# A change to a kernel

A Trainium2 kernel in raw Bass. Each change is traced through the code before it is run; then its result is given, and at the end why.

## The inputs

From the reference program:

~~~python
D_MODEL = 1024
BATCH = 1
SEQ = 512
DEPTH = 2
DEC_BATCH = 8
DEC_SEQ = 1
PAST_LEN = 1024
PAGE_SIZE = 128
N_MIXERS = 2
N_CONV_LAYERS = (DEPTH + 1) // 2
N_ATTN_LAYERS = DEPTH // 2
SC_WIDTH = 3
GROUPS = ((128, 1), (512, 4), (2048, 16))
N_GROUPS = len(GROUPS)
H_SLOT = 8
HEAD_DIM = 64
ATTN_WIDTH = H_SLOT * HEAD_DIM
QKV_WIDTH = N_GROUPS * 3 * ATTN_WIDTH
N_BUCKETS = 32
MAX_DISTANCE = 2048
QB = 128
D_FF = 2816
FFN_CONV_WIDTH = 3
EPS = 1e-6
SCALE = HEAD_DIM ** -0.5
NEG = -1e30
kernel_name = 'hybrid_shortconv_dilated_swa_convffn_step'
_drawn_inputs = setup_inputs
def setup_inputs(seed: int = 0) -> dict:
    key = jax.random.key(seed)
    ks = jax.random.split(key, 24)
    def nrm(k, shape, scale):
        return scale * jax.random.normal(k, shape, jnp.float32)
    buf = [min(win, PAST_LEN) for win, _ in GROUPS]
    return {
        'x_prompt': nrm(ks[0], (BATCH, SEQ, D_MODEL), 1.0),
        'x_sample': nrm(ks[1], (DEC_BATCH, DEC_SEQ, D_MODEL), 1.0),
        'state_sc_conv': nrm(ks[2], (N_CONV_LAYERS, DEC_BATCH, SC_WIDTH - 1, D_MODEL), 1.0),
        'cache_kv_d1': nrm(ks[3], (N_ATTN_LAYERS, DEC_BATCH, buf[0], 2, H_SLOT, HEAD_DIM), 1.0),
        'cache_kv_d4': nrm(ks[4], (N_ATTN_LAYERS, DEC_BATCH, buf[1], 2, H_SLOT, HEAD_DIM), 1.0),
        'cache_kv_d16': nrm(ks[5], (N_ATTN_LAYERS, DEC_BATCH, buf[2], 2, H_SLOT, HEAD_DIM), 1.0),
        'state_ffn_conv': nrm(ks[6], (DEPTH, DEC_BATCH, FFN_CONV_WIDTH - 1, D_FF), 1.0),
        'norm_mix': 1.0 + nrm(ks[7], (DEPTH, D_MODEL), 0.02),
        'norm_ffn': 1.0 + nrm(ks[8], (DEPTH, D_MODEL), 0.02),
        'sc_w_in': nrm(ks[9], (N_CONV_LAYERS, D_MODEL, 3 * D_MODEL), D_MODEL ** -0.5),
        'sc_conv_w': nrm(ks[10], (N_CONV_LAYERS, SC_WIDTH, D_MODEL), SC_WIDTH ** -0.5),
        'sc_w_out': nrm(ks[11], (N_CONV_LAYERS, D_MODEL, D_MODEL), D_MODEL ** -0.5),
        'attn_w_qkv': nrm(ks[12], (N_ATTN_LAYERS, D_MODEL, QKV_WIDTH), D_MODEL ** -0.5),
        'attn_q_norm': 1.0 + nrm(ks[13], (N_ATTN_LAYERS, HEAD_DIM), 0.02),
        'attn_k_norm': 1.0 + nrm(ks[14], (N_ATTN_LAYERS, HEAD_DIM), 0.02),
        'attn_w_out': nrm(ks[15], (N_ATTN_LAYERS, ATTN_WIDTH, D_MODEL), ATTN_WIDTH ** -0.5),
        'rel_bias': nrm(ks[16], (N_BUCKETS, N_GROUPS * H_SLOT), 0.5),
        'ffn_w_gate': nrm(ks[17], (DEPTH, D_MODEL, D_FF), D_MODEL ** -0.5),
        'ffn_w_up': nrm(ks[18], (DEPTH, D_MODEL, D_FF), D_MODEL ** -0.5),
        'ffn_conv_w': nrm(ks[19], (DEPTH, FFN_CONV_WIDTH, D_FF), FFN_CONV_WIDTH ** -0.5),
        'ffn_conv_b': nrm(ks[20], (DEPTH, D_FF), 0.02),
        'ffn_w_down': nrm(ks[21], (DEPTH, D_FF, D_MODEL), D_FF ** -0.5),
    }
def setup_inputs(seed=0):
    import zlib
    import numpy as np
    out = dict(_drawn_inputs(seed))
    spreads = {}
    factors = {'attn_q_norm': 8.0, 'attn_k_norm': 4.128, 'ffn_conv_b': 5.049}
    for name, (base, spread) in spreads.items():
        noise = np.random.default_rng([zlib.crc32(name.encode()), seed]).standard_normal(out[name].shape)
        drawn = base * np.exp(spread * noise) if base else spread * noise
        out[name] = __import__('jax').numpy.asarray(drawn.astype(out[name].dtype))
    for name, factor in factors.items():
        out[name] = (out[name] * factor).astype(out[name].dtype)
    return out
~~~

## The kernel

This version passes the check below. Parts that the changes do not touch are left out, as marked.

~~~python
import math
from contextlib import ExitStack
import numpy as np
import concourse.bass as bass
from concourse import mybir
F32 = mybir.dt.float32
F32R = mybir.dt.float32r
ALU = mybir.AluOpType
ACT = mybir.ActivationFunctionType
AX_X = mybir.AxisListType.X
P = 128
D = 1024
DK = D // P
SEQ = 512
NS = 8
HALF = 260
HP = SEQ // 2
HS = NS // 2
FF = 2816
FK = FF // P
H = 8
DH = 64
AW = H * DH
NP_ = AW // P
NG = 3
GROUPS = ((128, 1), (512, 4), (2048, 16))
# ... lines 27 to 29 left out
SCOL = (0, NBACK[0], NBACK[0] + NBACK[1])
NEW = (2, 0, 1)
SK = (P, P, NBACK[2] + NG)
NSC = sum(NBACK) + NG
NB = 32
# ... lines 35 to 38 left out
NCLS = 4
CW = SEQ + 2 + 3 * NS
CO = CW - 2
T0W = SEQ + NCLS - 1
TBW = T0W + 2 * P
V0 = 1024
VW = V0 + 512
PC_MIX, PC_FFN, PC_SCW = 0, 2 * DK, 4 * DK
PC_L = (7 * DK, 7 * DK + 4 * FK)
NPC = 7 * DK + 8 * FK
# ... lines 49 to 56 left out
    for g, off, n, top in ((0, 0, V0, SEQ - 1), (1, V0, 256, P - 1), (2, V0 + 256, 256, P - 1)):
        step = (1, 1, NCLS)[g]
# ... lines 59 to 79 left out
    def chunk(self, it, c):
        return it * self.per_body + (self.chunk0 + c)
    def tile(self, it, t):
        return it * self.tiles_per_body + (self.tile0 + t)
# ... lines 84 to 86 left out
    def end(self):
        return (self.chunk0 + self.per_body * self.iters, self.tile0 + self.tiles_per_body * self.iters,
                [a + b * self.iters for a, b in zip(self.loads0, self.slot_per_body)])
class Chain:
    def __init__(self, eng, sem):
        self.eng, self.sem, self.base = eng, sem, 0
        self.it, self.per, self.local = 0, 0, 0
    def begin(self, it=0, per=0):
        self.it, self.per, self.local = it, per, 0
    def after(self, ins):
        ins.then_inc(self.sem, 1)
        self.local += 1
        self.eng.wait_ge(self.sem, self.it * self.per + (self.base + self.local))
    def end(self, iters=1):
        assert iters == 1 or self.local == self.per, (self.local, self.per)
        self.base += self.local * iters
def build(nc, x_prompt, x_sample, state_sc, cache1, cache4, cache16, state_ffn, norm_mix, norm_ffn, sc_w_in,
# ... lines 104 to 109 left out
    bias_vec = nc.dram_tensor("bias_vec", (H, VW), F32, kind="Internal").ap()
    new_kv = nc.dram_tensor("new_kv", (NS, NG, 2, AW), F32, kind="Internal").ap()
    new_q = nc.dram_tensor("new_q", (NS, NG, AW), F32, kind="Internal").ap()
    bias_tab = nc.dram_tensor("bias_tab", (H, P, TBW), F32, kind="Internal").ap()
    with ExitStack() as ctx:
        def sb(name, shape, dt=F32):
            return ctx.enter_context(nc.sbuf_tensor(name, shape, dt))
        def sem(name):
            return ctx.enter_context(nc.semaphore(name))
        x = sb("x", [P, DK, 2, HALF])
        with ExitStack() as same:
            hh = same.enter_context(nc.sbuf_tensor("hh", [P, DK, 2, HALF], F32R))
            hl = same.enter_context(nc.sbuf_tensor("hl", [P, DK, 2, HALF], F32R))
# ... lines 123 to 126 left out
        wh = [sb(f"wh{s}", [P, DK, P], F32R) for s in range(2)]
        wl = [sb(f"wl{s}", [P, DK, P], F32R) for s in range(2)]
        u = sb("u", [P, CW])
        cv = sb("cv", [P, CO])
        sv = sb("sv", [P, CO])
        sq = sv[:, 0:2 * HALF].rearrange("p (h n) -> p h n", h=2)
        y32 = sb("y32", [P, 2, HALF])
        t1 = sb("t1", [P, 2, HALF])
        params = sb("params", [P, NPC])
        hist_sc = sb("hist_sc", [P, 16, DK])
        hist_ffn = sb("hist_ffn", [P, 2, 16, FK])
        newh = sb("newh", [P, 18 * FK])
        newh_tok = sb("newh_tok", [P, 4 * P])
# ... lines 140 to 142 left out
        gq = sb("gq", [P, 2])
        small = sb("small", [P, 8])
        ACTB = 2 * FK * 2 * HALF
        with ExitStack() as same:
            yh_r = same.enter_context(nc.sbuf_tensor("yh", [P, FK, 2, HALF], F32R))[:]
            yl_r = same.enter_context(nc.sbuf_tensor("yl", [P, FK, 2, HALF], F32R))[:]
# ... lines 149 to 172 left out
        rb = sb("rb", [NB + 1, NG * H])
        pt_last = sb("pt_last", [P, 2 * P])
        acc = ctx.enter_context(nc.psum_tensor("acc", [P, 2, 2, 512], F32))
        M = ctx.enter_context(nc.psum_tensor("M", [P, 2, 512], F32))
        N = ctx.enter_context(nc.psum_tensor("N", [P, 2, 512], F32))
        chunk_loaded = [sem(f"chunk_loaded{s}") for s in range(4)]
        hi_done = sem("hi_done")
        split_done = sem("split_done")
        chunk_used = sem("chunk_used")
# ... lines 182 to 188 stand in the diff
        pool_set = sem("pool_set")
        setup_t = sem("setup_t")
        params_ready = sem("params_ready")
        gain_ready = sem("gain_ready")
        xt_ready = sem("xt_ready")
        x_ready = sem("x_ready")
        h_ready = sem("h_ready")
        sq_ready = sem("sq_ready")
        hl_ready = sem("hl_ready")
        ssq_ready = sem("ssq_ready")
        ms_ready = sem("ms_ready")
        r_ready = sem("r_ready")
        u_ready = sem("u_ready")
        c0_ready = sem("c0_ready")
        rows_kept = sem("rows_kept")
        conv_done = sem("conv_done")
        silu_ready = sem("silu_ready")
        y_ready = sem("y_ready")
        yh_ready = sem("yh_ready")
        yl_ready = sem("yl_ready")
        rows_t = sem("rows_t")
        rows_tok = sem("rows_tok")
        vec_mm = sem("vec_mm")
        vec_sb = sem("vec_sb")
        vec_out = sem("vec_out")
        tab_out = sem("tab_out")
# ... lines 215 to 254 left out
        out_done = sem("out_done")
# ... lines 256 to 261 left out
        S_IN, S_OUT, S_GU0, S_DN0, S_QKV, S_WO, S_GU1, S_DN1 = stages
# ... lines 263 to 280 left out
        W = NS * H
# ... lines 282 to 287 left out
        xin = big[:, 0:4 * D].rearrange("p (t n) -> p t n", t=4)
        xs_in = big[0:NS, 4 * D:5 * D]
        rows = big[:, 5 * D:5 * D + 10 * P].rearrange("p (t n) -> p t n", t=10)
        hotb = big[0:NB + 1, 5 * D + 10 * P:5 * D + 10 * P + VW]
        vec_sb_t = big[0:H, 8 * D:8 * D + VW]
        ytok = big[:, 0:4 * D].rearrange("p (s n) -> p s n", s=4)
        xs_c = big[:, 4 * D:4 * D + DK * NS].rearrange("p (k n) -> p k n", k=DK)
        ys_tok = big[0:NS, 5 * D:6 * D]
        block = ctx.enter_context(nc.Block())
        @block.sync
        def _(sp):
            def load(st, it, c, w, k0, k1, col):
                g = st.chunk(it, c)
                sp.wait_ge(split_done, g + (4 if c == 0 and (st is S_QKV or (st is S_WO and it == 0)) else 1))
# ... lines 302 to 319 stand in the diff
            ffn(0, S_GU0, S_DN0)
            w = kmajor(w_qkv[0])
            with sp.Fori(0, NP_) as it:
                for c in range(9):
                    load(S_QKV, it, c, w, 0, DK, it * P + c * AW)
            wo = kmajor(attn_w_out[0])
            for c in range(4):
                load(S_WO, 0, c, wo, 0, NP_, c * P)
            def cache_load(b, kv, dst, done):
                for g in range(NG):
                    src = caches[g][0, b].rearrange("(n s) k h d -> n s k (h d)", s=GROUPS[g][1])[:, 0, kv, :]
                    sp.dma_start(dst[0:NBACK[g], g, :], src).then_inc(done, 16)
                sp.dma_start(dst[NBACK[2]:SK[2], 2, :], new_kv[b, :, kv, :]).then_inc(done, 16)
            sp.wait_ge(samp_rows, 16 * 3)
# ... lines 334 to 355 left out
        def _(pool):
# ... lines 357 to 370 left out
            with pool.Fori(0, NS) as b:
                n = 0
                for g, rows, pieces, desc in plan:
                    for i in range(pieces):
                        pool.wait_ge(chunk_used, b * 24 + (8 + 5 * n))
                        n += 1
                        lo = i * rows * row
# ... lines 378 to 391 left out
        def prompt(a):
            return a[:, :, 0:HP]
        def sample(a):
            return a[:, :, HP:HALF]
        u_prompt = u[:, 2:2 + SEQ].rearrange("p (h n) -> p h n", h=2)
        u_rows = u[:, 2 + SEQ:CW].rearrange("p (b w) -> p b w", w=3)
        u_new = u_rows[:, :, 2].rearrange("p (h n) -> p h n", h=2)
        def conv_rows(a):
            return a[:, SEQ + 2:CO:3].rearrange("p (h n) -> p h n", h=2)
        def conv_prompt(a):
            return a[:, 0:SEQ].rearrange("p (h n) -> p h n", h=2)
        UNITS = [(hh_, c) for hh_ in range(2) for c in range(NCLS)]
        OUT_ALL = 16 * (2 + 2 * 5 + NG + 5)
        YOFF = (0, NP_ + 1)
# ... lines 406 to 435 stand in the diff
                nc.scalar.activation(wh[c % 2][:, 0:k], wraw[:, c % 4, 0:k], ACT.Copy).then_inc(hi_done, 1)
            def step(st, it, c, last=False):
                g = st.chunk(it, c)
                act.wait_ge(chunk_used, g + 1)
                if last and c >= st.per_body - 2:
                    return
                for di, cc in ahead(st, c):
                    split_hi(st, it + di, cc)
            def gained(norm, m, n):
                act.wait_ge(x_ready, n + 1)
                c = GAIN[norm]
                act.wait_ge(ssq_ready, n + 1)
                nc.scalar.activation(hh[:, bass.ds(m, 1)], x[:, bass.ds(m, 1)], ACT.Copy,
                                     scale=params[:, bass.ds(m + c, 1)]).then_inc(h_ready, 1)
                nc.scalar.activation(sq, x[:, bass.ds(m, 1)].rearrange("p o h n -> p (o h) n"),
                                     ACT.Square).then_inc(sq_ready, 1)
            def rms(norm):
                act.wait_ge(ms_ready, 2 * norm + 2)
                ch.after(nc.scalar.activation(r[:], r[:], ACT.Ln))
                nc.scalar.activation(r[:], r[:], ACT.Exp, scale=-0.5).then_inc(r_ready, 1)
            def conv_act(v, f, hist, keep, nk, wcol, bcol):
# ... lines 457 to 461 left out
                act.wait_ge(u_ready, v + 1)
                if bcol is None:
                    nc.scalar.activation(cv[:], u[:, 0:CO], ACT.Copy,
                                         scale=params[:, bass.ds(f + wcol, 1)]).then_inc(c0_ready, 1)
                else:
                    nc.scalar.activation(cv[:], u[:, 0:CO], ACT.Identity, bias=params[:, bass.ds(f + bcol, 1)],
                                         scale=params[:, bass.ds(f + wcol, 1)]).then_inc(c0_ready, 1)
                k = newh[:, 0:18 * nk].rearrange("p (x f) -> p x f", f=nk)[:, :, bass.ds(f, 1)]
                nc.scalar.activation(k[:, 0:16].rearrange("p (b w) o -> p b (w o)", w=2), u_rows[:, :, 1:3], ACT.Copy)
                nc.scalar.activation(k[:, 16:18].rearrange("p w o -> p (w o)"), u[:, SEQ:SEQ + 2],
                                     ACT.Copy).then_inc(rows_kept, 1)
            def y_hi(n, slot):
# ... lines 474 to 503 stand in the diff
                with act.Fori(0, FK // 2) as it:
                    ch.begin(it, 2)
                    for i in range(2):
                        f = it * 2 + i
                        step(gu, it, 2 * i)
                        conv_act(f + v0, f, hist_ffn[:, layer], newh, FK, pc, pc + 3 * FK)
                        act.wait_ge(conv_done, f + (v0 + 2))
                        nc.scalar.activation(sv[:], cv[:], ACT.Silu).then_inc(silu_ready, 1)
# ... lines 512 to 514 left out
                rows_out(layer)
                def down(it, last):
                    for c in range(12):
                        step(dn, it, c, last)
                        if c % 3 == 2 and next_norm is not None:
                            m = it * 4 + c // 3
                            gained(next_norm, m, m + x0)
                if next_norm is None:
# ... lines 523 to 528 stand in the diff
                    rms(next_norm)
                    ch.end()
            def rows_out(layer):
                act.wait_ge(rows_tok, layer + 2)
                srows = s_ffn[layer].rearrange("b w (k p) -> (b w k) p", p=P)
                prows = p_ffn[layer].rearrange("b w (k p) -> (b w k) p", p=P)
                ns, nt = 16 * FK, 18 * FK // 4
                for j in range(4):
                    lo, hi = j * nt, (j + 1) * nt
                    if lo < ns:
                        n = min(hi, ns) - lo
                        act.dma_start(srows[lo:lo + n, :], newh_tok[0:n, j * P:(j + 1) * P]).then_inc(out_done, 16)
                    if hi > ns:
# ... lines 542 to 562 stand in the diff
                                     accum_out=small[:, 2:3]).then_inc(e_ready, 1)
            def pt_copy(n, pt=PT):
                act.wait_ge(pt_ready, n + 1)
                nc.scalar.activation(pt[1], N[:, 1, 0:256], ACT.Copy).then_inc(pt_act, 1)
            def head_rms(pair, i):
                q = pair * 6 + i
                act.wait_ge(qms_ready, q + 1)
                t = inv[:, i, :].rearrange("p (h n) -> p h n", h=2)
# ... lines 571 to 594 left out
            def pair_y(pair):
                act.wait_ge(o_kept, pair * 8 + 8)
                dst = yh_r[:, bass.ds(pair, 1), :, 0:HP].rearrange("p o h n -> p (o h) n")
# ... lines 598 to 637 left out
            for g in range(NG):
                act.dma_start(s_kv[g][0, :, KEEP[g] - 1].rearrange("b k h d -> b k (h d)"), kv_s[:, g]) \
                    .then_inc(out_done, 16)
            for n in range(8):
                if n:
                    pt_copy((NP_ - 1) * 8 + n - 1, PT_LAST)
                exp_unit((NP_ - 1) * 8 + n)
            pt_copy(NP_ * 8 - 1, PT_LAST)
            pair_y(NP_ - 1)
            act.wait_ge(samp_m, 1)
            nc.scalar.activation(se[0:64], sl[0:64], ACT.Exp, bias=small[0:64, 4:5], scale=-1.0,
                                 accum_out=small[0:64, 5:6]).then_inc(samp_e, 1)
# ... lines 650 to 656 stand in the diff
                    gained(3, it * 4 + c, it * 4 + (c + 3 * DK))
            ch.begin()
            rms(3)
            ch.end()
            ffn(1, S_GU1, S_DN1, 3, DK + FK, DK + FK, 4 * DK, None)
            for t in range(4):
                act.wait_ge(fin_s, t + 1)
                act.dma_start(y_prompt[0, t * P:(t + 1) * P, :], ytok[:, t, :]).then_inc(out_done, 16)
            act.wait_ge(fin_s, 5)
            act.dma_start(y_sample.rearrange("b s n -> (b s) n"), ys_tok).then_inc(out_done, 16)
            act.wait_ge(kv_out, 16 * 9 * NP_)
            act.wait_ge(out_done, OUT_ALL)
        @block.vector
        def _(dve):
            V = nc.vector
            ch = Chain(dve, dve_chain)
            def split_lo(st, it, c):
                dve.wait_ge(hi_done, st.chunk(it, c) + 1)
                k = split_tiles(st, c)
                V.tensor_tensor(wl[c % 2][:, 0:k], wraw[:, c % 4, 0:k], wh[c % 2][:, 0:k].bitcast(F32),
                                ALU.subtract).then_inc(split_done, 1)
            def splits(st, it, c, last=False):
                if last and c >= st.per_body - 2:
                    return
                for di, cc in ahead(st, c):
                    split_lo(st, it + di, cc)
            def gained(norm, m, n, last=False):
                hm = hh[:, bass.ds(m, 1)].rearrange("p o h n -> p (o h) n").bitcast(F32)
                xm = x[:, bass.ds(m, 1)].rearrange("p o h n -> p (o h) n")
                dve.wait_ge(h_ready, n + 1)
                V.scalar_tensor_tensor(out=hl[:, bass.ds(m, 1)].rearrange("p o h n -> p (o h) n"), in0=xm,
                                       scalar=params[:, bass.ds(m + GAIN[norm], 1)], in1=hm,
                                       op0=ALU.mult, op1=ALU.subtract).then_inc(hl_ready, 1)
                dve.wait_ge(sq_ready, n + 1)
                dve.wait_ge(ssq_ready, n + 1)
                V.tensor_tensor(ssq[:], ssq[:], sq, ALU.add).then_inc(ssq_ready, 1)
            def rms(norm):
                dve.wait_ge(ms_ready, 2 * norm + 1)
                V.tensor_scalar(r[:], N[:, :, 0:HALF], EPS, None, ALU.add).then_inc(ms_ready, 1)
                ch.after(V.memset(ssq[:], 0.0))
                dve.wait_ge(r_ready, norm + 1)
            def residual(st, it, c, par, m, n):
                xm = x[:, bass.ds(m, 1)].rearrange("p o h n -> p (o h) n")
                dve.wait_ge(chunk_used, st.chunk(it, c) + 1)
                V.tensor_tensor(xm, acc[:, par, :, 0:HALF], xm, ALU.add).then_inc(x_ready, 1)
                dve.wait_ge(x_ready, n + 1)
                dve.sem_inc(acc_free, 1)
            def taps(v, f, w1, w2):
                dve.wait_ge(c0_ready, v + 1)
                ch.after(V.scalar_tensor_tensor(out=cv[:], in0=u[:, 1:1 + CO], scalar=params[:, bass.ds(f + w1, 1)],
                                                in1=cv[:], op0=ALU.mult, op1=ALU.add))
                V.scalar_tensor_tensor(out=cv[:], in0=u[:, 2:2 + CO], scalar=params[:, bass.ds(f + w2, 1)],
                                       in1=cv[:], op0=ALU.mult, op1=ALU.add).then_inc(conv_done, 1)
            def y_lo(n, slot):
                dve.wait_ge(yh_ready, n + 1)
                V.tensor_tensor(yl_r[:, bass.ds(slot, 1)].rearrange("p o h n -> p (o h) n"), y32[:],
                                yh[:, bass.ds(slot, 1)].rearrange("p o h n -> p (o h) n"),
                                ALU.subtract).then_inc(yl_ready, 1)
                dve.wait_ge(yl_ready, n + 1)
            V.memset(small[:, 0:1], 0.0).then_inc(split_done, 4)
            V.memset(small[:, 7:8], EPS).then_inc(conv_done, 1)
# ... lines 718 to 768 stand in the diff
                    V.tensor_copy(newh_tok[:, 0:P], N[:, 1, 0:P])
                    V.tensor_copy(newh_tok[0:16, P:2 * P], N[0:16, 1, P:2 * P]).then_inc(rows_tok, 1)
                else:
# ... lines 772 to 784 stand in the diff
            def ffn(layer, gu, dn, v0, x0, next_norm, rows_n):
                pc = PC_L[layer]
                with dve.Fori(0, FK // 2) as it:
                    ch.begin(it, 6)
                    for i in range(2):
                        f = it * 2 + i
                        dve.wait_ge(chunk_used, gu.chunk(it, 2 * i) + 1)
                        dve.wait_ge(rows_kept, f + (v0 + 1))
                        V.tensor_tensor(u_prompt, acc[:, 0, :, 0:HP], prompt(r), ALU.mult)
                        V.tensor_tensor(u_new, acc[:, 0, :, HP:HALF], sample(r), ALU.mult).then_inc(u_ready, 1)
                        dve.wait_ge(u_ready, f + (v0 + 1))
                        dve.sem_inc(acc_free, 1)
# ... lines 797 to 998 left out
            for j in range(2):
                last = V.tensor_copy(xs_c[:, :, j * HS:(j + 1) * HS], x[:, :, j, HP:HALF])
# ... lines 1001 to 1008 left out
        def _(pe):
            T = nc.tensor
            def transpose(out, in_):
                k = in_.shape[0]
                return T.transpose(out, in_, ident[0:k, 0:k])
            def products(st, it, c, par, nk, xh, xl, k0, first, last, inserts=None, free_d=2):
                g = st.chunk(it, c)
                pe.wait_ge(split_done, g + 5)
                for k in range(nk):
                    if inserts and k in inserts:
                        inserts[k]()
                    for n, (w, a) in enumerate(((wh, xh), (wh, xl), (wl, xh))):
                        for h2 in range(2):
                            ins = T.matmul(acc[:, par, h2, 0:HALF], w[c % 2][:, k, :], a[:, k0 + k, h2, :],
                                           start=(first and k == 0 and n == 0),
                                           stop=(last and k == nk - 1 and n == 2))
                ins.then_inc(chunk_used, 1)
            def free_acc(st, it, t, d=2):
                pe.wait_ge(acc_free, st.tile(it, t) + (3 - d))
            def mean_square(norm):
                pe.wait_ge(ssq_ready, (norm + 1) * DK + 1)
                for h2 in range(2):
                    ins = T.matmul(N[:, h2, 0:HALF], rms_ones[:], ssq[:, h2, :], start=True, stop=True)
                ins.then_inc(ms_ready, 1)
            def first_chunk(norm):
                def at(k):
                    pe.wait_ge(hl_ready, norm * DK + k + 1)
# ... lines 1036 to 1086 stand in the diff
                    products(gu, 0, c, c % 2, DK, hh, hl, 0, True, True, first_chunk(norm) if c == 0 else None)
                with pe.Fori(1, FK // 2) as it:
                    for c in range(4):
                        free_acc(gu, it, c)
                        products(gu, it, c, c % 2, DK, hh, hl, 0, True, True)
                pe.wait_ge(rows_kept, DK + (layer + 1) * FK + 1)
                nt = 18 * FK // 4
                for j in range(4):
                    ins = transpose(N[0:nt, 1, j * P:(j + 1) * P], newh[:, j * nt:(j + 1) * nt])
                ins.then_inc(rows_t, 1)
# ... lines 1097 to 1118 left out
            def unit_transpose(n):
                pe.wait_ge(p_ready, n + 1)
                for j in range(6):
                    ins = transpose(N[:, j // 4, (j % 4) * P:(j % 4 + 1) * P], pr[:, j * P:(j + 1) * P])
# ... lines 1123 to 1282 left out
    for i, shape in enumerate(_OUTS):
# ... lines 1284 to 1287 left out
~~~

## The check

Each version is built for the chip and then run in the instruction-level simulator with its race detector on. The run must end, and the outputs must be finite and agree with the reference within bounds. A version can fail by a data race, a semaphore race, a deadlock, NaN or inf, wrong values, a read of memory that it has not written, or a refusal by the build. The simulator fills memory that was never written with NaN and refuses most reads of bytes that still belong to an earlier tile.

## Change 1, to the kernel above

~~~diff
--- before.py
+++ after.py
@@ -182,7 +182,9 @@
         acc_free = sem("acc_free")
         dve_chain = sem("dve_chain")
         act_chain = sem("act_chain")
-        setup_in = sem("setup_in")
+        x_in = [sem(f"x_in{i}") for i in range(2)]
+        xs_arrived = sem("xs_arrived")
+        gain_rows_in = sem("gain_rows_in")
         rows_in = sem("rows_in")
         gains_in = sem("gains_in")
         rb_in = sem("rb_in")
@@ -302,18 +304,61 @@
                 sp.dma_start(wraw[:, c % 4, 0:k1 - k0, :], w[:, k0:k1, bass.ds(col, P)]) \
                     .then_inc(chunk_loaded[c % 4], 16)
             w = kmajor(sc_w_in[0])
-            with sp.Fori(0, 2) as it:
-                for c in range(12):
-                    load(S_IN, it, c, w, 0, DK, it * (4 * P) + (c % 3) * D + (c // 3) * P)
+            def load_in(it, c):
+                load(S_IN, it, c, w, 0, DK, it * (4 * P) + (c % 3) * D + (c // 3) * P)
+            x_tok = x_prompt[0].rearrange("(t p) n -> p t n", p=P)
+            sp.dma_start(xin[:, :, 0:D // 2], x_tok[:, :, 0:D // 2]).then_inc(x_in[0], 16)
+            load_in(0, 0)
+            sp.dma_start(xin[:, :, D // 2:D], x_tok[:, :, D // 2:D]).then_inc(x_in[1], 16)
+            for c in range(1, 4):
+                load_in(0, c)
+            for i in range(2):
+                sp.dma_start(rows[0:3 * FK, 1 + i, :], ffn_conv_w[i].rearrange("j (k p) -> (j k) p", p=P)) \
+                    .then_inc(rows_in, 16)
+                sp.dma_start(rows[3 * FK:4 * FK, 1 + i, :],
+                             ffn_conv_b[i:i + 1, :].rearrange("o (k p) -> (o k) p", p=P)).then_inc(rows_in, 16)
+            sp.dma_start(rows[:, 3, :], state_sc.rearrange("l b w (k p) -> (l b w k) p", p=P)).then_inc(rows_in, 16)
+            for i in range(2):
+                hr = state_ffn[i].rearrange("b w (k p) -> (b w k) p", p=P)
+                for j in range(3):
+                    n = min(P, 16 * FK - j * P)
+                    sp.dma_start(rows[0:n, 4 + 3 * i + j, :], hr[j * P:j * P + n, :]).then_inc(rows_in, 16)
+            sp.dma_start(rb[0:NB, :], rel_bias).then_inc(rb_in, 16)
+            sp.dma_start(hotb, hot).then_inc(rb_in, 16)
+            for i in range(2):
+                sp.dma_start(gq[i * DH:(i + 1) * DH, 0:1], q_norm.rearrange("o d -> d o")).then_inc(gains_in, 16)
+                sp.dma_start(gq[i * DH:(i + 1) * DH, 1:2], k_norm.rearrange("o d -> d o")).then_inc(gains_in, 16)
+            for c in range(4, 12):
+                load_in(0, c)
+            for c in range(12):
+                load_in(1, c)
             w = kmajor(sc_w_out[0])
             with sp.Fori(0, 2) as it:
                 for c in range(4):
                     load(S_OUT, it, c, w, 0, DK, it * (4 * P) + c * P)
             def ffn(layer, gu, dn):
                 wg, wu, wd = kmajor(w_gate[layer]), kmajor(w_up[layer]), kmajor(w_down[layer])
-                with sp.Fori(0, FK // 2) as it:
+                def gate_up(it):
                     for c in range(4):
                         load(gu, it, c, (wg, wu)[c % 2], 0, DK, it * (2 * P) + (c // 2) * P)
+                def table_rows(off, step_, w, dst):
+                    sp.dma_start(bias_tab[:, :, dst:dst + w],
+                                 bass.AP(bias_vec.tensor, off, [[VW, H], [-step_, P], [1, w]])).then_inc(tab_out, 16)
+                first = 0
+                if layer == 0:
+                    gate_up(0)
+                    sp.wait_ge(vec_sb, 1)
+                    sp.dma_start(bias_vec, vec_sb_t).then_inc(vec_out, 16)
+                    gate_up(1)
+                    sp.wait_ge(vec_out, 16)
+                    table_rows(NCLS * (P - 1), NCLS, T0W, 0)
+                    gate_up(2)
+                    table_rows(V0 + P - 1, 1, P, T0W)
+                    gate_up(3)
+                    table_rows(V0 + 256 + P - 1, 1, P, T0W + P)
+                    first = 4
+                with sp.Fori(first, FK // 2) as it:
+                    gate_up(it)
                 with sp.Fori(0, 2) as it:
                     for c in range(12):
                         load(dn, it, c, wd, *DN_CUT[c % 3], it * (4 * P) + (c // 3) * P)
@@ -406,30 +451,13 @@
         @block.scalar
         def _(act):
             ch = Chain(act, act_chain)
-            for t in range(4):
-                act.dma_start(xin[:, t, :], x_prompt[0, t * P:(t + 1) * P, :]).then_inc(setup_in, 16)
-            act.dma_start(xs_in, x_sample.rearrange("b s n -> (b s) n")).then_inc(setup_in, 16)
-            act.dma_start(rows[0:2 * DK, 0, :], norm_mix.rearrange("l (k p) -> (l k) p", p=P)).then_inc(rows_in, 16)
+            act.dma_start(rows[0:2 * DK, 0, :], norm_mix.rearrange("l (k p) -> (l k) p", p=P)) \
+                .then_inc(gain_rows_in, 16)
             act.dma_start(rows[2 * DK:4 * DK, 0, :], norm_ffn.rearrange("l (k p) -> (l k) p", p=P)) \
-                .then_inc(rows_in, 16)
+                .then_inc(gain_rows_in, 16)
             act.dma_start(rows[4 * DK:7 * DK, 0, :], sc_conv_w.rearrange("l j (k p) -> (l j k) p", p=P)) \
-                .then_inc(rows_in, 16)
-            for i in range(2):
-                act.dma_start(rows[0:3 * FK, 1 + i, :], ffn_conv_w[i].rearrange("j (k p) -> (j k) p", p=P)) \
-                    .then_inc(rows_in, 16)
-                act.dma_start(rows[3 * FK:4 * FK, 1 + i, :],
-                              ffn_conv_b[i:i + 1, :].rearrange("o (k p) -> (o k) p", p=P)).then_inc(rows_in, 16)
-            act.dma_start(rows[:, 3, :], state_sc.rearrange("l b w (k p) -> (l b w k) p", p=P)).then_inc(rows_in, 16)
-            for i in range(2):
-                hr = state_ffn[i].rearrange("b w (k p) -> (b w k) p", p=P)
-                for j in range(3):
-                    n = min(P, 16 * FK - j * P)
-                    act.dma_start(rows[0:n, 4 + 3 * i + j, :], hr[j * P:j * P + n, :]).then_inc(rows_in, 16)
-            for i in range(2):
-                act.dma_start(gq[i * DH:(i + 1) * DH, 0:1], q_norm.rearrange("o d -> d o")).then_inc(gains_in, 16)
-                act.dma_start(gq[i * DH:(i + 1) * DH, 1:2], k_norm.rearrange("o d -> d o")).then_inc(gains_in, 16)
-            act.dma_start(rb[0:NB, :], rel_bias).then_inc(rb_in, 16)
-            act.dma_start(hotb, hot).then_inc(rb_in, 16)
+                .then_inc(gain_rows_in, 16)
+            act.dma_start(xs_in, x_sample.rearrange("b s n -> (b s) n")).then_inc(xs_arrived, 16)
             def split_hi(st, it, c):
                 k = split_tiles(st, c)
                 act.wait_ge(chunk_loaded[c % 4], st.loads(it, c))
@@ -474,30 +502,23 @@
                 act.wait_ge(y_ready, n + 1)
                 nc.scalar.activation(yh_r[:, bass.ds(slot, 1)].rearrange("p o h n -> p (o h) n"), y32[:],
                                      ACT.Copy).then_inc(yh_ready, 1)
+            nc.scalar.preload_act_table_set("natural_log_exp_and_others")
             act.wait_ge(params_ready, 1)
-            nc.scalar.preload_act_table(ACT.Copy)
-            for c in range(2):
-                split_hi(S_IN, 0, c)
             for m in range(DK):
                 gained(0, m, m)
-            act.wait_ge(vec_sb, 1)
-            act.dma_start(bias_vec, vec_sb_t).then_inc(vec_out, 16)
+                if m < 2:
+                    split_hi(S_IN, 0, m)
+            step(S_IN, 0, 0)
             rms(0)
+            act.wait_ge(params_ready, 2)
+            for v in range(DK):
+                it, j = v // 4, v % 4
+                for c in range(3):
+                    if v or c:
+                        step(S_IN, it, 3 * j + c)
+                conv_act(v, v, hist_sc, newh, DK, PC_SCW, None)
+                y_hi(v, v)
             ch.end()
-            nc.scalar.preload_act_table(ACT.Silu)
-            with act.Fori(0, 2) as it:
-                ch.begin(it, 4)
-                for j in range(4):
-                    for c in range(3):
-                        step(S_IN, it, 3 * j + c)
-                    v = it * 4 + j
-                    conv_act(v, v, hist_sc, newh, DK, PC_SCW, None)
-                    y_hi(v, v)
-            ch.end(2)
-            act.wait_ge(rows_tok, 1)
-            act.dma_start(s_sc.rearrange("l b w (k p) -> (l b w k) p", p=P), newh_tok[:, 0:P]).then_inc(out_done, 16)
-            act.dma_start(p_sc.rearrange("l b w (k p) -> (l b w k) p", p=P), newh_tok[0:16, P:2 * P]) \
-                .then_inc(out_done, 16)
             def ffn(layer, gu, dn, norm, v0, y0, x0, next_norm):
                 nc.scalar.preload_act_table(ACT.Silu)
                 pc = PC_L[layer]
@@ -523,6 +544,7 @@
                     down(0, False)
                     down(1, True)
                 else:
+                    nc.scalar.preload_act_table_set("natural_log_exp_and_others")
                     with act.Fori(0, 2) as it:
                         down(it, False)
                     ch.begin()
@@ -542,21 +564,22 @@
                         a = max(lo, ns)
                         act.dma_start(prows[a - ns:hi - ns, :], newh_tok[a - lo:nt, j * P:(j + 1) * P]) \
                             .then_inc(out_done, 16)
-            act.wait_ge(vec_out, 16)
-            for off, step_, w, dst in ((NCLS * (P - 1), NCLS, T0W, 0), (V0 + P - 1, 1, P, T0W),
-                                       (V0 + 256 + P - 1, 1, P, T0W + P)):
-                act.dma_start(bias_tab[:, :, dst:dst + w],
-                              bass.AP(bias_vec.tensor, off, [[VW, H], [-step_, P], [1, w]])).then_inc(tab_out, 16)
-            with act.Fori(0, 2) as it:
-                for c in range(4):
-                    step(S_OUT, it, c)
-                    gained(1, it * 4 + c, it * 4 + (c + DK))
+            for c in range(8):
+                it = c // 4
+                step(S_OUT, it, c % 4)
+                gained(1, c, c + DK)
+                if c == 1:
+                    act.wait_ge(rows_tok, 1)
+                    act.dma_start(s_sc.rearrange("l b w (k p) -> (l b w k) p", p=P), newh_tok[:, 0:P]) \
+                        .then_inc(out_done, 16)
+                    act.dma_start(p_sc.rearrange("l b w (k p) -> (l b w k) p", p=P), newh_tok[0:16, P:2 * P]) \
+                        .then_inc(out_done, 16)
             ch.begin()
             rms(1)
             ch.end()
+            act.wait_ge(vec_out, 16)
             ffn(0, S_GU0, S_DN0, 1, DK, DK, 2 * DK, 2)
             act.wait_ge(tab_out, 48)
-            nc.scalar.preload_act_table_set("natural_log_exp_and_others")
             def exp_unit(n):
                 act.wait_ge(neg_ready, n + 1)
                 nc.scalar.activation(pr[:], lg[:], ACT.Exp, bias=small[:, 1:2], scale=-1.0,
@@ -650,7 +673,6 @@
             act.wait_ge(samp_o, 1)
             dst = yh_r[:, 0:NP_, :, HP:HALF]
             nc.scalar.activation(dst, os_.rearrange("p q (h n) -> p q h n", h=2), ACT.Copy).then_inc(yh_ready, 1)
-            nc.scalar.preload_act_table(ACT.Copy)
             with act.Fori(0, 2) as it:
                 for c in range(4):
                     step(S_WO, it, c)
@@ -718,51 +740,54 @@
             V.memset(u[:, 0:2], 0.0).then_inc(rows_kept, 1)
             V.memset(rb[NB:NB + 1, :], 1.0).then_inc(gain_ready, 1)
             V.memset(ssq[:], 0.0).then_inc(ssq_ready, 1)
+            V.memset(small[:, 6:7], 0.0).then_inc(acc_free, 2)
             dve.wait_ge(setup_t, 1)
-            V.tensor_copy(params[:], M[:, 0, 0:NPC])
-            V.tensor_copy(hist_sc[:].rearrange("p x f -> p (x f)"), M[:, 1, 0:P])
-            V.tensor_copy(hist_ffn[:].rearrange("p l x f -> p l (x f)"), acc[:, 1, :, 0:16 * FK]) \
-                .then_inc(params_ready, 1)
-            dve.wait_ge(params_ready, 1)
-            V.memset(small[:, 0:1], 0.0).then_inc(acc_free, 2)
+            V.tensor_copy(params[:, 0:7 * DK], N[:, 1, 0:7 * DK]).then_inc(params_ready, 1)
+            V.tensor_copy(x[:, :, :, HP:HALF],
+                          N[:, 1, 64:64 + DK * NS].rearrange("p (m h n) -> p m h n", m=DK, h=2))
+            for m in range(DK):
+                dve.wait_ge(xt_ready, m + 1)
+                V.tensor_copy(x[:, m, :, 0:HP], M[:, m % 2, :].rearrange("p (h n) -> p h n", h=2)) \
+                    .then_inc(x_ready, 1)
+                gained(0, m, m)
+                if m < 2:
+                    split_lo(S_IN, 0, m)
+            splits(S_IN, 0, 0)
+            rms(0)
+            bb, cc_, xx = t1, y32, sv[:, 0:2 * HALF].rearrange("p (h n) -> p h n", h=2)
+            for v in range(DK):
+                it, j = v // 4, v % 4
+                for c, dst in enumerate((bb[:], cc_[:], xx)):
+                    k = 3 * j + c
+                    dve.wait_ge(chunk_used, S_IN.chunk(it, k) + 1)
+                    src = M if v == 0 and c == 2 else acc[:, k % 2]
+                    V.tensor_tensor(dst, src[:, :, 0:HALF], r[:], ALU.mult).then_inc(acc_free, 1)
+                    if v or c:
+                        splits(S_IN, it, k)
+                    if v == 0 and c == 1:
+                        dve.wait_ge(setup_t, 2)
+                        V.tensor_copy(params[:, 7 * DK:NPC], N[:, 0, 0:8 * FK])
+                        V.tensor_copy(hist_sc[:].rearrange("p x f -> p (x f)"), N[:, 0, 8 * FK:8 * FK + P])
+                        V.tensor_copy(hist_ffn[:, 0].rearrange("p x f -> p (x f)"), N[:, 1, 0:16 * FK]) \
+                            .then_inc(params_ready, 1)
+                dve.wait_ge(acc_free, S_IN.tile(it, 3 * j + 2) + 3)
+                dve.wait_ge(rows_kept, v + 1)
+                V.tensor_tensor(u_prompt, prompt(cc_), prompt(xx), ALU.mult)
+                V.tensor_tensor(u_new, sample(cc_), sample(xx), ALU.mult).then_inc(u_ready, 1)
+                dve.wait_ge(u_ready, v + 1)
+                taps(v, v, PC_SCW + DK, PC_SCW + 2 * DK)
+                dve.wait_ge(conv_done, v + 2)
+                ch.after(V.tensor_tensor(prompt(y32), prompt(bb), conv_prompt(cv), ALU.mult))
+                ch.after(V.tensor_tensor(sample(y32), sample(bb), conv_rows(cv), ALU.mult))
+                dve.sem_inc(y_ready, 1)
+                y_lo(v, v)
+                if v == 0:
+                    dve.wait_ge(setup_t, 3)
+                    V.tensor_copy(hist_ffn[:, 1].rearrange("p x f -> p (x f)"), N[:, 1, 0:16 * FK]) \
+                        .then_inc(params_ready, 1)
+            ch.end()
             dve.wait_ge(gains_in, 64)
             V.tensor_scalar(gq[:, 0:1], gq[:, 0:1], SCALE, None, ALU.mult).then_inc(gain_ready, 1)
-            for c in range(2):
-                split_lo(S_IN, 0, c)
-            for m in range(DK):
-                dve.wait_ge(xt_ready, m + 1)
-                V.tensor_copy(x[:, m, :, 0:HP], M[:, m % 2, :].rearrange("p (h n) -> p h n", h=2))
-                V.tensor_copy(x[:, m, :, HP:HALF], N[:, 0, m * NS:(m + 1) * NS].rearrange("p (h n) -> p h n", h=2)) \
-                    .then_inc(x_ready, 1)
-                gained(0, m, m)
-                if m == 2:
-                    dve.wait_ge(vec_mm, 1)
-                    V.tensor_copy(vec_sb_t[:, 0:1024], acc[0:H, 1].rearrange("p h n -> p (h n)"))
-                    V.tensor_copy(vec_sb_t[:, 1024:1536], acc[0:H, 0, 0, :]).then_inc(vec_sb, 1)
-            rms(0)
-            ch.end()
-            bb, cc_, xx = t1, y32, sv[:, 0:2 * HALF].rearrange("p (h n) -> p h n", h=2)
-            with dve.Fori(0, 2) as it:
-                ch.begin(it, 12)
-                for j in range(4):
-                    v = it * 4 + j
-                    for c, dst in enumerate((bb[:], cc_[:], xx)):
-                        k = 3 * j + c
-                        dve.wait_ge(chunk_used, S_IN.chunk(it, k) + 1)
-                        V.tensor_tensor(dst, acc[:, k % 2, :, 0:HALF], r[:], ALU.mult).then_inc(acc_free, 1)
-                        splits(S_IN, it, k)
-                    dve.wait_ge(acc_free, S_IN.tile(it, 3 * j + 2) + 3)
-                    dve.wait_ge(rows_kept, v + 1)
-                    V.tensor_tensor(u_prompt, prompt(cc_), prompt(xx), ALU.mult)
-                    V.tensor_tensor(u_new, sample(cc_), sample(xx), ALU.mult).then_inc(u_ready, 1)
-                    dve.wait_ge(u_ready, v + 1)
-                    taps(v, v, PC_SCW + DK, PC_SCW + 2 * DK)
-                    dve.wait_ge(conv_done, v + 2)
-                    ch.after(V.tensor_tensor(prompt(y32), prompt(bb), conv_prompt(cv), ALU.mult))
-                    ch.after(V.tensor_tensor(sample(y32), sample(bb), conv_rows(cv), ALU.mult))
-                    dve.sem_inc(y_ready, 1)
-                    y_lo(v, v)
-            ch.end(2)
             def rows_flush(n):
                 dve.wait_ge(rows_t, n + 1)
                 if n == 0:
@@ -772,13 +797,16 @@
                     dve.wait_ge(out_done, 16 * (2 if n == 1 else 7 + NG))
                     nt = 18 * FK // 4
                     V.tensor_copy(newh_tok[0:nt, :], N[0:nt, 1, :]).then_inc(rows_tok, 1)
-            rows_flush(0)
-            with dve.Fori(0, 2) as it:
-                for c in range(4):
-                    m = it * 4 + c
-                    residual(S_OUT, it, c, c % 2, m, m + DK)
-                    splits(S_OUT, it, c)
-                    gained(1, m, m + DK)
+            for m in range(DK):
+                it, c = m // 4, m % 4
+                residual(S_OUT, it, c, c % 2, m, m + DK)
+                splits(S_OUT, it, c)
+                gained(1, m, m + DK)
+                if m == 1:
+                    rows_flush(0)
+                    dve.wait_ge(vec_mm, 1)
+                    V.tensor_copy(vec_sb_t[:, 0:1024], M[0:H].rearrange("p h n -> p (h n)"))
+                    V.tensor_copy(vec_sb_t[:, 1024:1536], N[0:H, 0, :]).then_inc(vec_sb, 1)
             ch.begin()
             rms(1)
             ch.end()
@@ -1036,51 +1064,102 @@
                     if k == DK - 1:
                         mean_square(norm)
                 return {k: (lambda k=k: at(k)) for k in range(DK)}
+            def k_step(dst, c, k, xh, xl, first, last):
+                for n, (w, a) in enumerate(((wh, xh), (wh, xl), (wl, xh))):
+                    for h2 in range(2):
+                        ins = T.matmul(dst[:, h2, 0:HALF], w[c % 2][:, k, :], a[:, k, h2, :],
+                                       start=(first and n == 0), stop=(last and n == 2))
+                return ins
             pe.wait_ge(pool_set, 6)
-            pe.wait_ge(rows_in, 16 * 14)
-            transpose(M[:, 0, 0:7 * DK], rows[0:7 * DK, 0, :])
-            for i in range(2):
-                transpose(M[:, 0, PC_L[i]:PC_L[i] + 4 * FK], rows[0:4 * FK, 1 + i, :])
-                for j in range(3):
-                    n = min(P, 16 * FK - j * P)
-                    transpose(acc[:, 1, i, j * P:j * P + n], rows[0:n, 4 + 3 * i + j, :])
-            transpose(M[:, 1, 0:P], rows[:, 3, :]).then_inc(setup_t, 1)
-            pe.wait_ge(setup_in, 16 * 5)
+            pe.wait_ge(gain_rows_in, 16 * 3)
+            transpose(N[:, 1, 0:7 * DK], rows[0:7 * DK, 0, :])
+            pe.wait_ge(xs_arrived, 16)
             for m in range(DK):
-                transpose(N[:, 0, m * NS:(m + 1) * NS], xs_in[:, m * P:(m + 1) * P])
-            pe.wait_ge(params_ready, 1)
-            for m in range(DK):
+                ins = transpose(N[:, 1, 64 + m * NS:64 + (m + 1) * NS], xs_in[:, m * P:(m + 1) * P])
+            ins.then_inc(setup_t, 1)
+            def x_transpose(m):
+                if m % 4 == 0:
+                    pe.wait_ge(x_in[m // 4], 16)
                 if m >= 2:
                     pe.wait_ge(x_ready, m - 1)
                 for t in range(4):
                     ins = transpose(M[:, m % 2, t * P:(t + 1) * P], xin[:, t, m * P:(m + 1) * P])
                 ins.then_inc(xt_ready, 1)
-                if m == 1:
-                    pe.wait_ge(rb_in, 32)
-                    pe.wait_ge(gain_ready, 1)
-                    for g, lo, out in ((0, 0, acc[0:H, 1, 0, :]), (0, 512, acc[0:H, 1, 1, :]),
-                                       (1, V0, acc[0:H, 0, 0, 0:256]), (2, V0 + 256, acc[0:H, 0, 0, 256:512])):
-                        w = out.shape[-1]
-                        ins = T.matmul(out, rb[:, g * H:(g + 1) * H], hotb[:, lo:lo + w], start=True, stop=True)
-                    ins.then_inc(vec_mm, 1)
-            pe.wait_ge(vec_sb, 1)
+            for m in range(2):
+                x_transpose(m)
+            free_acc(S_IN, 0, 0)
+            free_acc(S_IN, 0, 1)
+            for m in range(DK):
+                if m + 2 < DK:
+                    x_transpose(m + 2)
+                pe.wait_ge(hl_ready, m + 1)
+                if m == 0:
+                    pe.wait_ge(split_done, 5)
+                ins = k_step(acc[:, 0], 0, m, hh, hl, m == 0, m == DK - 1)
+                if m == DK - 1:
+                    ins.then_inc(chunk_used, 1)
+                if m == 2:
+                    pe.wait_ge(split_done, 6)
+                if m >= 2:
+                    k_step(acc[:, 1], 1, m - 2, hh, hl, m == 2, False)
+            k_step(acc[:, 1], 1, DK - 2, hh, hl, False, False)
+            k_step(acc[:, 1], 1, DK - 1, hh, hl, False, True).then_inc(chunk_used, 1)
+            mean_square(0)
+            pe.wait_ge(split_done, 7)
+            pe.wait_ge(x_ready, DK)
+            for k in range(DK):
+                if k == 4:
+                    pe.wait_ge(ms_ready, 2)
+                    pe.wait_ge(rows_in, 16 * 11)
+                    for i in range(2):
+                        transpose(N[:, 0, i * 4 * FK:(i + 1) * 4 * FK], rows[0:4 * FK, 1 + i, :])
+                    transpose(N[:, 0, 8 * FK:8 * FK + P], rows[:, 3, :])
+                    for j in range(3):
+                        n = min(P, 16 * FK - j * P)
+                        ins = transpose(N[:, 1, j * P:j * P + n], rows[0:n, 4 + j, :])
+                    ins.then_inc(setup_t, 1)
+                ins = k_step(M, 0, k, hh, hl, k == 0, k == DK - 1)
+            ins.then_inc(chunk_used, 1)
+            def state_rows():
+                pe.wait_ge(params_ready, 2)
+                for j in range(3):
+                    n = min(P, 16 * FK - j * P)
+                    ins = transpose(N[:, 1, j * P:j * P + n], rows[0:n, 7 + j, :])
+                ins.then_inc(setup_t, 1)
+            for c in range(3, 12):
+                free_acc(S_IN, 0, c)
+                products(S_IN, 0, c, c % 2, DK, hh, hl, 0, True, True, {4: state_rows} if c == 3 else None)
             for c in range(12):
-                free_acc(S_IN, 0, c)
-                products(S_IN, 0, c, c % 2, DK, hh, hl, 0, True, True, first_chunk(0) if c == 0 else None)
-            with pe.Fori(1, 2) as it:
-                for c in range(12):
-                    free_acc(S_IN, it, c)
-                    products(S_IN, it, c, c % 2, DK, hh, hl, 0, True, True)
+                free_acc(S_IN, 1, c)
+                products(S_IN, 1, c, c % 2, DK, hh, hl, 0, True, True)
+            pe.wait_ge(yl_ready, DK - 1)
+            for c in range(2):
+                free_acc(S_OUT, 0, c)
+                pe.wait_ge(split_done, S_OUT.chunk(0, c) + 5)
+                for k in range(DK - 1):
+                    k_step(acc[:, c], c, k, yh_r, yl_r, k == 0, False)
+            pe.wait_ge(yl_ready, DK)
+            for c in range(2):
+                k_step(acc[:, c], c, DK - 1, yh_r, yl_r, False, True).then_inc(chunk_used, 1)
             pe.wait_ge(rows_kept, DK + 1)
+            pe.wait_ge(params_ready, 3)
             transpose(N[:, 1, 0:P], newh[:, 0:P])
             transpose(N[0:16, 1, P:2 * P], newh[:, P:P + 16]).then_inc(rows_t, 1)
-            pe.wait_ge(yl_ready, DK - 1)
-            with pe.Fori(0, 2) as it:
-                for c in range(4):
-                    free_acc(S_OUT, it, c)
-                    products(S_OUT, it, c, c % 2, DK, yh_r, yl_r, 0, True, True,
-                             {DK - 1: lambda: pe.wait_ge(yl_ready, DK)} if c == 0 else None)
+            pe.wait_ge(rb_in, 32)
+            pe.wait_ge(gain_ready, 1)
+            for g, lo, out in ((0, 0, M[0:H, 0, :]), (0, 512, M[0:H, 1, :]),
+                               (1, V0, N[0:H, 0, 0:256]), (2, V0 + 256, N[0:H, 0, 256:512])):
+                w = out.shape[-1]
+                ins = T.matmul(out, rb[:, g * H:(g + 1) * H], hotb[:, lo:lo + w], start=True, stop=True)
+            ins.then_inc(vec_mm, 1)
+            for c in range(2, 4):
+                free_acc(S_OUT, 0, c)
+                products(S_OUT, 0, c, c % 2, DK, yh_r, yl_r, 0, True, True)
+            for c in range(4):
+                free_acc(S_OUT, 1, c)
+                products(S_OUT, 1, c, c % 2, DK, yh_r, yl_r, 0, True, True)
             pe.wait_ge(rows_tok, 1)
+            pe.wait_ge(vec_sb, 1)
             def ffn(layer, gu, dn, y0, norm):
                 for c in range(4):
                     free_acc(gu, 0, c)
~~~

### Trace

1. Hunks in order.
 - Semaphores: `setup_in` is replaced by `x_in[0..1]`, `xs_arrived` and `gain_rows_in`.
 - SP: `load_in` is unrolled, and x, row, bias and gain loads sit between chunks 0–3 and 4–11. `ffn` gains `gate_up`, the `bias_vec` store and the `table_rows` DMAs.
 - ACT preamble: keeps only the gain rows and `xs_in`.
 - ACT S_IN: one table set, splits inside the `gained` loop, `step(S_IN, 0, 0)`, `rms(0)`, a wait on `params_ready` 2, then eight unrolled tiles.
 - ACT later: S_OUT unrolled with the state stores at c == 1, a `vec_out` wait before `ffn(0)`, and table preloads moved.
 - DVE: `params` copied in two parts, x copies, splits, S_IN unrolled with chunk 2 read from `M`, setup copies at v = 0, S_OUT unrolled with the bias vector at m == 1.
 - PE: setup transposes into `N`, chunks 0 and 1 interleaved per k, chunk 2 into `M`, bias vector matmuls moved to `M` and `N`.

2. Semaphore names. Does anything still use `setup_in`? The diff removes its five increments and the PE wait of 80, and the printed lines show no other user. `gain_rows_in` receives 3 × 16 and is waited on at 48. `rows_in` receives 4 + 1 + 6 = 11 DMAs and is waited on at 16 × 11. `rb_in` gets 32. `x_in[i]` gets 16 each, and `x_transpose` waits at m = 0 (columns 0–511) and m = 4 (columns 512–1023). The counts agree.

3. SP start. `load` waits for `split_done` at g + 1. The memset gives 4, so chunks 0–3 (waits 1–4) go out, and so do all row loads, before chunk 4 asks for 5. No setup load is stuck behind a split.

4. PSUM at the start. `N[:, 1, 0:56]` holds gains and `N[:, 1, 64:128]` the samples, both under `setup_t` 1. DVE copies them out, and `mean_square(0)` writes `N` only after `ssq_ready` 9, which follows on DVE. `x_transpose(m)` waits for `x_ready` m − 1, so `M[:, m % 2]` is already copied out. Chunk 2 takes `M` after `x_ready` 8. Chunks 0 and 1 use `acc[:, 0]` and `acc[:, 1]`, which are separate 2 KiB banks per half, so the interleaved start flags cannot clear one another; the Trainium skill's PSUM page limits a start's clearing to its own bank. Those accesses are ordered.

5. The `gained` loop. ACT does `gained(0,0)`, split_hi 0, `gained(0,1)`, split_hi 1, then m = 2..7. DVE does the x copy, `gained`, and split_lo 0 and 1 in the same places. ACT at m = 1 waits for `x_ready` 2 and `ssq_ready` 2, which DVE gives after split_lo 0, whose `hi_done` 1 ACT has already issued. PE at m = 0 wants `split_done` 5 and at m = 2 wants 6; both arrive. At m = 7 `chunk_used` becomes 1, and after the tail it becomes 2. This part runs.

6. Chunk 2's split. ACT `step(S_IN, 0, 0)` waits for `chunk_used` 1 and splits what `ahead` returns. The body of `ahead` is not printed, but `wh` and `wl` have two slots, chunks 0 and 1 are split first, and `last and c >= st.per_body - 2` stops the last two; so step c splits chunk c + 2. `hi_done` becomes 3. DVE `splits(S_IN, 0, 0)` waits for 3 and makes `split_done` 7. `rms(0)` then passes: `ms_ready` 1 from PE, 2 from DVE, then `r_ready` 1 from ACT.

7. Who gives `params_ready` 2, and what precedes it? ACT after `rms(0)` runs `act.wait_ge(params_ready, 2)`, and only then enters the v loop, whose first action at v = 0 is `step(S_IN, 0, 1)` (c = 0 is skipped). That step would issue split_hi for chunk 3 and raise `hi_done` to 4.
 DVE at v = 0, c = 0: waits `chunk_used` 1, writes `bb`, `acc_free` 3, no split. At c = 1: waits `chunk_used` 2, writes `cc_`, `acc_free` 4, then `if v or c: splits(S_IN, it, k)` with k = 1. Its split_lo of chunk 3 opens with `dve.wait_ge(hi_done, 4)`. Only after that come `dve.wait_ge(setup_t, 2)`, the copies and `.then_inc(params_ready, 1)`.

8. Can another line break this ring? Could chunk 3 be split earlier? In `step(S_IN, 0, 0)` only `chunk_used` 1 is known, while `wh[1]` still feeds chunk 1, so a two-slot buffer leaves chunk 3 to step 1, which is the step ACT has not reached. Is there another increment of `params_ready`? The printed ones are the 56-column gain copy (1), the c == 1 copy (2) and the end of v == 0 (3); the old code raised it once. Before the third can run, DVE must pass c == 1. So ACT holds at `params_ready` 1 waiting for 2, and DVE holds at `hi_done` 3 waiting for 4. Each engine's stream is executed in order, so neither wait can be passed over.

9. PE meanwhile. Chunk 2 has `split_done` 7, `ms_ready` 2 and `rows_in` 176, so it completes: `setup_t` 2 and `chunk_used` 3 arrive. At chunk 3, `free_acc` wants `acc_free` 4 and gets it, then `products` wants `split_done` 3 + 5 = 8, which needs the same split_lo. PE stops too. SP has loaded chunk 6 (`split_done` 7) and stops on chunk 7, which wants 8. Nothing outside the ring can release it.

10. The remaining places. `vec_out` before `ffn(0)`: SP's store follows `gate_up(0)`, whose last wait is `split_done` 36, met by chunk 31's split at S_OUT step 5, so that order closes. `table_rows` gives 3 × 16 = 48 for `tab_out`. `state_rows` refills `N[:, 1]` after `params_ready` 2, and the row transposes later wait for 3. These are sound but are never reached.

11. Weighing. No printed access before the stop is unordered, and the new operands are legal TensorE and VectorE accesses of PSUM. The ring of step 7 depends on program order alone, not on timing, so it should be met on every schedule during the first S_IN tile. The forecast is a deadlock between ACT's `params_ready` 2 and DVE's `hi_done` 4.

Verdict before the run: it deadlocks (chance of passing: 3 in 100).

### Result

The version deadlocked.

~~~text
DeadlockException: Deadlock detected!
simulate(): machine quiescent with 46 timeline(s) still parked — deadlock:
  core 0 I-2169: parked on SemWait { wait: SyncWait { sync_type: semaphore, id: 104, ant_name: Some("hi_done"), wait_mode: sem_ge_imm, wait_value: Some(4), wait_reg: None }, receive_overhead_ns: 7 }
  core 0 I-4143: parked on SemWait { wait: SyncWait { sync_type: semaphore, id: 105, ant_name: Some("split_done"), wait_mode: sem_ge_imm, wait_value: Some(8), wait_reg: None }, receive_overhead_ns: 29 }
[cut]
~~~

## Trying a fix

Step 7 names the ring: `hi_done` 4 is DVE's wait, while `split_done` 8 fits PE's chunk 3 or SP's load of chunk 7. The message's cut leaves ACT's `params_ready` 2 unseen. That wait can go after steps 1 and 2, directly before the first `conv_act`.

~~~diff
--- before.py
+++ after.py
@@ -511,5 +511,4 @@
             step(S_IN, 0, 0)
             rms(0)
-            act.wait_ge(params_ready, 2)
             for v in range(DK):
                 it, j = v // 4, v % 4
@@ -517,4 +516,6 @@
                     if v or c:
                         step(S_IN, it, 3 * j + c)
+                if v == 0:
+                    act.wait_ge(params_ready, 2)
                 conv_act(v, v, hist_sc, newh, DK, PC_SCW, None)
                 y_hi(v, v)
~~~

ACT now reaches `hi_done` 4 on `chunk_used` 2, so DVE can pass its split, copy the setup rows and raise `params_ready` to 2. Step 2 needs only `chunk_used` 3, which PE gives without `params_ready` 2. The wait still precedes the first read of `hist_sc`, and no count changes. The main risk is a second fault in the reordered PSUM, S_OUT or table sections, never reached before; their printed counts close. Chance of passing: 85 in 100.

The patched version passed the check.

The run confirms that moving the wait ends the deadlock and that no second fault stood behind it; the patched version was not run on a chip. The patch cures the fault, adds no order and gives up no part of the change. "Step 2 needs only `chunk_used` 3" is false: its split also waits on `chunk_loaded[c % 4]`, for chunk 4, whose load needs `split_done` 5, already reached. That `conv_act` reads `hist_sc` rests on left-out lines.

## Why change 1 failed

The deciding rule comes from the code: each engine's waits stand in program order, and two of them form a cycle. A chip would hang as well, since every printed increment that would satisfy either wait stands behind the other (not run).

In the earlier kernel DVE raised `params_ready` before any split.

The trace in hindsight. Steps 7 and 8 decided it.

Step 5 is false in part: "`x_ready` 2 and `ssq_ready` 2, which DVE gives after split_lo 0". Only `x_ready` 2 comes after it. `ssq_ready` 2 is raised inside `gained(0, 0)`, before split_lo 0. The ordering conclusion is unaffected. Step 1 misplaces the x loads: SP issues them before chunk 0 and between chunks 0 and 1, not between chunks 0–3 and 4–11; this does not touch the ring.

Step 6 inferred from the unprinted `ahead` that step c splits chunk c + 2; the parked wait for `hi_done` 4 agrees with that.

Recounted and right: `rows_in` 11 × 16 = 176, `acc_free` 4 at chunk 3, and `split_done` 36 after chunk 31's split at S_OUT step 5. The patched version shows that the later places in step 10 also run in the simulator.

To carry over. When a wait is added or moved ahead of other work, list what the waiting engine still owes the engine that raises the semaphore, directly or through other engines. Check that none of it is needed before that raise in the raising engine's program order.
